# A change to a kernel

A Trainium2 kernel in raw Bass. Each change is traced through the code before it is run; then its result is given, and at the end why.

## The inputs

From the reference program:

~~~python
D_MODEL = 1024
BATCH = 1
SEQ = 512
DEPTH = 1
DEC_BATCH = 8
DEC_SEQ = 1
PAST_LEN = 4096
PAGE_SIZE = 128
N_META = 16
MIX_WIDTH = D_MODEL
SSM_WIDTH = MIX_WIDTH // 2
CONV_WIDTH = MIX_WIDTH - SSM_WIDTH
SSM_GROUP_CH = 16
SSM_GROUPS = SSM_WIDTH // SSM_GROUP_CH
SSM_STATE = 64
CONV_HEADS = 8
CONV_HEAD_DIM = CONV_WIDTH // CONV_HEADS
CONV_K = 3
N_EXPERTS = 32
TOP_K = 4
D_FF = D_MODEL
SWIGLU_LIMIT = 7.0
SWIGLU_ALPHA = 1.702
MOE_BLOCK = 128
EPS = 1e-5
DT_MIN = 1e-3
DT_MAX = 1e-1
kernel_name = "hymba_s5_shortconv_moe_step"
~~~

The reference program's inputs, by name, type and shape:

~~~text
x_prompt: float32 [1, 512, 1024]
x_sample: float32 [8, 1, 1024]
state_ssm_re: float32 [1, 8, 32, 64]
state_ssm_im: float32 [1, 8, 32, 64]
state_conv: float32 [1, 8, 2, 512]
meta_tokens: float32 [16, 1024]
norm_mix: float32 [1, 1024]
w_in: float32 [1, 1024, 2048]
ssm_a_re: float32 [1, 32, 64]
ssm_a_im: float32 [1, 32, 64]
ssm_log_dt: float32 [1, 32]
ssm_b_re: float32 [1, 32, 64, 16]
ssm_b_im: float32 [1, 32, 64, 16]
ssm_c_re: float32 [1, 32, 16, 64]
ssm_c_im: float32 [1, 32, 16, 64]
ssm_d: float32 [1, 512]
w_glu: float32 [1, 512, 512]
b_glu: float32 [1, 512]
conv_w: float32 [1, 3, 512]
norm_out_ssm: float32 [1, 512]
norm_out_conv: float32 [1, 512]
w_out: float32 [1, 1024, 1024]
norm_ffn: float32 [1, 1024]
w_router: float32 [1, 1024, 32]
b_router: float32 [1, 32]
w_gate_up: float32 [1, 32, 1024, 2048]
b_gate_up: float32 [1, 32, 2048]
w_down: float32 [1, 32, 1024, 1024]
b_down: float32 [1, 32, 1024]
norm_final: float32 [1024]
~~~

## The kernel

This version passes the check below. Parts that the changes do not touch are left out, as marked.

~~~python
import math
from contextlib import ExitStack
import concourse.bass as bass
from concourse import mybir
F32 = mybir.dt.float32
F32R = mybir.dt.float32r
BF16 = mybir.dt.bfloat16
I32 = mybir.dt.int32
U32 = mybir.dt.uint32
ALU = mybir.AluOpType
ACT = mybir.ActivationFunctionType
AX_X = mybir.AxisListType.X
P = 128
D = 1024
KD = D // P
NMETA, SEQ, NDEC = 16, 512, 8
NPROMPT = NMETA + SEQ
TOK = NPROMPT + NDEC
# ... lines 19 to 21 left out
MT = W // P
GROUPS, GCH, NS = 32, 16, 64
GP = GROUPS // 2
# ... lines 25 to 29 left out
E = 32
# ... lines 31 to 33 left out
LIMIT = 7.0
ALPHA = 1.702
# ... lines 36 to 52 stand in the diff
NOVER = TOK * TOPK // Q_SLOTS + 1
Q_TILES = TOK // Q_SLOTS + 1
# ... lines 55 to 57 left out
SLOTS = 6
MISS = 4096.0
# ... lines 60 to 71 left out
def hybrid_step(nc, a, out):
    scratch = {
        "u": nc.dram_tensor("u_shuffle", [W, CH, YC], F32).ap(),
        "hf": nc.dram_tensor("ffn_in", [TOK, D], F32).ap(),
        "acc": nc.dram_tensor("token_sums", [TOK, D], F32).ap(),
        "bias": nc.dram_tensor("bias_rows", [E, 4, 3, 512], BF16).ap(),
    }
    with ExitStack() as ctx:
        def sb(stack, name, shape, dt=F32):
            return stack.enter_context(nc.sbuf_tensor(name, shape, dt))
        def sem(name):
            return ctx.enter_context(nc.semaphore(name))
        bank = [ctx.enter_context(nc.psum_tensor(f"bank{i}", [P, 512], F32)) for i in range(8)]
        keep = {
            "x": sb(ctx, "x", [P, NT, D]),
            "ident": sb(ctx, "ident", [P, P]),
            "ones": sb(ctx, "ones_col", [P, 1]),
            "conv_ss": sb(ctx, "conv_ss", [P, NT]),
            "pcol": sb(ctx, "pcol", [P, PC]),
                "ring_lo": sb(ctx, "ring_lo", [P, 16, 1024]),
        }
        with ExitStack() as st:
# ... lines 94 to 100 left out
            with ExitStack() as s2:
# ... lines 102 to 104 left out
                landed = keep["landed"]
                experts(nc, a, out, scratch, s2, sb, sem, bank, keep, mid, tables, landed)
def mixer(nc, a, out, scratch, stack, sb, sem, bank, keep, mid):
    def buf(name, shape, dt=F32):
        return sb(stack, name, shape, dt)
    x, ident = keep["x"], keep["ident"]
# ... lines 111 to 145 left out
    FIRST = ((0, 2), (2, 3), (3, NT))
# ... lines 147 to 172 left out
    NM, CW, NOS, NOC, DS, BG = 0, 8, 20, 24, 28, 32
# ... lines 174 to 180 left out
    x_in = [sem(f"m_x_in{i}") for i in range(NT)]
# ... lines 182 to 632 left out
        def done(ins):
            count[0] += 1
            ins.then_inc(dve_step, 1)
            dve.wait_ge(dve_step, count[0])
# ... lines 637 to 695 left out
        mag, rho, kk, r, hh, h2, sn, vs, t0, t1, cs, er, ei, er2, ei2, nr, den, cr, ci = (sm[:, i, :] for i in range(19))
        are, aim, dre, dim = (par[:, i, :] for i in range(4))
        BIG = 12582912.0
# ... lines 699 to 779 left out
        def wide(v):
            return v.rearrange("p (g t h) -> p g t h", g=GP, t=CH)
# ... lines 782 to 908 left out
def loop_tables(stack, sb):
    return {
        "rank": sb(stack, "rank", [P, NT, E]),
        "slotval": sb(stack, "slotval", [P, NT, E, 2, 3], BF16),
        "iota_s": sb(stack, "iota_s", [P, P]),
        "iota_h": sb(stack, "iota_h", [P, P]),
        "iota_q": sb(stack, "iota_q", [P, P]),
        "one_b": sb(stack, "one_b", [P, 1], BF16),
        "bias": sb(stack, "bias", [P, 512], BF16),
# ... lines 918 to 920 left out
        "spare": sb(stack, "spare", [P, 1]),
        "zero": sb(stack, "zero", [P, 1]),
        "full": sb(stack, "full", [P, 1]),
# ... lines 924 to 933 stand in the diff
        src = a["w_gate_up"][0].rearrange("e (p k) n -> e p k n", p=P)[e, :, 2 * j:2 * j + 2, :]
        dst = keep["ring_lo"][:, 4 * j:4 * j + 4, :].rearrange("p (k u) n -> p k (u n)", k=2)
# ... lines 936 to 940 left out
def bias_load(eng, scratch, tb, e, c):
    return eng.dma_start(tb["bias"][32 * c:32 * c + 3, :], scratch["bias"][e, c])
def bias_load_small(eng, scratch, rows_b, e, c):
    src = scratch["bias"].rearrange("e (f h) r (u n) -> e h u r f n", f=2, u=2)[e, c // 2, c % 2]
    return eng.dma_start(rows_b[32 * c:32 * c + 3, :].rearrange("r (f n) -> r f n", f=2), src)
# ... lines 946 to 949 left out
def router(nc, a, scratch, stack, sb, sem, bank, keep, mid, tb):
    def buf(name, shape, dt=F32):
        return sb(stack, name, shape, dt)
    x, ident = keep["x"], keep["ident"]
    ymix, cmix, w_out = mid["ymix"], mid["cmix"], mid["w_out"]
    xg, onehot = loop_views(mid)[0], loop_views(mid)[1]
    sq = buf("sq", [P, MT, TOK])
    gffn = buf("gffn", [P, D])
    hf = buf("hf", [P, 2, D])
# ... lines 959 to 962 left out
    tri = buf("tri", [P, P], BF16)
    mixv = buf("mixv", [P, 3, 2 * NT])
    row = buf("row", [P, 5, NT])
    lg = buf("lg", [P, NT, E])
    top = buf("top", [P, NT, 8])
# ... lines 968 to 973 stand in the diff
    gate = buf("gate", [P, NT, E])
# ... lines 975 to 982 left out
    tokv = buf("tokv", [P, NT])
# ... lines 984 to 989 stand in the diff
    pos_rank_i = buf("pos_rank_i", [P, NPOS], I32)
    pos_rank = buf("pos_rank", [P, NPOS])
    order_row = buf("order_row", [E, E])
# ... lines 993 to 997 left out
    by_size = buf("by_size", [E, 1])
    at_pos = buf("at_pos", [E, NPOS], BF16)
    cap = buf("cap", [E, 2])
    left_over = buf("left_over", [E, 1])
    tiles_in = buf("tiles_in", [E, Q_TILES])
    extra = buf("extra", [E, 1])
    extra_b = buf("extra_b", [E, 1], BF16)
    before = buf("before", [E, 1])
# ... lines 1006 to 1015 left out
    keep["landed"] = [sem(f"landed{j}") for j in range(LOADS)]
    keep["loop"] = {n: sem("e_" + n) for n in "onehot idx x_in xT_psum x_hi x_lo w_hi w_lo sel_psum bias_used".split()}
    e = keep["loop"]
    keep["rest"] = {"onehot": (s["consts"], 1), "sel_psum": (s["first_psum"], 1), "sel": (s["mix_var"], 1), "row": (s["mix_root"], 1),
                    "idx": (s["wr"], 1), "x_in": (sem("rest_x_in"), 0), "xT": (s["count_psum"], 1), "x_s": (s["xg_clear"], 1),
                    "sums": (s["upto_psum"], 1), "clip": (s["extra"], 1), "sig": (s["tabs"], 1), "h": (s["held"], 1),
                    "hT": (s["rank_psum"], NT), "h_s": (s["exp"], NT), "y_psum": (s["x_var"], NT), "y_sb": (s["x_root"], NT),
                    "stored": (sem("rest_stored"), 0), "used": (s["mask"], NT), "bias": (s["wr_in"], 32)}
# ... lines 1024 to 1027 left out
    bias_in, bias_in0 = keep["spent"]["bias_in"]
    acc_set, acc_set0 = keep["spent"]["acc_set"]
    bdn_in, bdn_in0 = keep["spent"]["bdn_in"]
    keep["bd_added"] = sem("bd_added")
# ... lines 1032 to 1042 stand in the diff
        if q == 0:
            o = 32 * (2 * h + c)
# ... lines 1045 to 1047 left out
    def _(sp):
        sp.dma_start(w_r[:], a["w_router"][0].rearrange("(k p) e -> p k e", p=P)).then_inc(s["wr_in"], 16)
        sp.dma_start(b_r[:], a["b_router"].to_broadcast([P, E])).then_inc(s["wr_in"], 16)
# ... lines 1051 to 1055 left out
        for q, i in enumerate(TILES):
            if q == Q:
                sp.wait_ge(s["mm"], 4 * Q + 3)
                for j in (4, 5):
                    weight_load(sp, a, keep, mid, 0, j).then_inc(keep["landed"][j], 16)
            sp.wait_ge(s["x_new"], 2 * q + 2)
            sp.dma_start(scratch["acc"][i * P:i * P + rows(i), :], x[0:rows(i), i, :]).then_inc(acc_set, 16)
            sp.wait_ge(s["hf"], q + 1)
# ... lines 1064 to 1070 stand in the diff
        sp.wait_ge(e["x_in"], 16)
        for j in range(6, LOADS):
            weight_load(sp, a, keep, mid, 0, j).then_inc(keep["landed"][j], 16)
    @block.gpsimd
    def _(pool):
        g = nc.gpsimd
        steps = [0]
        def done(ins):
            steps[0] += 1
# ... lines 1080 to 1094 stand in the diff
            pool.dma_start(bq[c * E:(c + 1) * E, :], a["b_gate_up"][0][:, c * 512:(c + 1) * 512]).then_inc(s["bias_in"], 16)
        done(g.memset(tb["one_b"][:], 1.0))
        pool.wait_ge(s["bias_in"], 64)
# ... lines 1098 to 1103 left out
        for c in range(4):
            pool.dma_start(scratch["bias"][:, c], bparts[c * E:(c + 1) * E]).then_inc(s["bias_set"], 16)
        pool.wait_ge(s["bias_set"], 16 * 4)
        pool.wait_ge(s["mm"], 4 * NT)
        g.memset(xg, 0.0).then_inc(s["xg_clear"], 1)
        pool.wait_ge(s["xg_clear"], 1)
# ... lines 1110 to 1117 stand in the diff
        def near_rsqrt(out, half, v, signal):
            count[0] += 1
# ... lines 1120 to 1122 left out
        def take_xT(q):
            n = rows(TILES[q])
            act.wait_ge(s["xT_psum"], q + 1)
# ... lines 1126 to 1182 left out
        act.wait_ge(s["hf"], NT)
# ... lines 1184 to 1189 left out
        act.wait_ge(s["gT_psum"], 2)
# ... lines 1191 to 1203 stand in the diff
            i, n = TILES[0], rows(TILES[0])
# ... lines 1205 to 1303 left out
        nc.tensor.transpose(bank[3][:, 0:P], gate4[:, Q].rearrange("p c e -> p (c e)"), ident[:]).then_inc(s["gT_psum"], 1)
# ... lines 1305 to 1313 left out
        for i in range(NT):
            last = nc.tensor.matmul(bank[6][:, 208:214], onehot[:, i, :], tb["slotval"][:, i, 0, :, :].rearrange("p b c -> p (b c)"),
# ... lines 1316 to 1329 stand in the diff
    def _(dve):
        v = nc.vector
        steps = [0]
        def done(ins):
            steps[0] += 1
            ins.then_inc(s["step"], 1)
            dve.wait_ge(s["step"], steps[0])
# ... lines 1337 to 1352 left out
        v.tensor_reduce(fold[:], ident[:].rearrange("p (c e) -> p e c", c=P // E), AX_X, ALU.add)
        dve.wait_ge(s["mix_root"], 1)
        done(newton(mixv[:, 0], mixv[:, 1], mixv[:, 2]))
# ... lines 1356 to 1386 stand in the diff
            dve.wait_ge(s["mm"], 4 * q + 2 * h + 1)
# ... lines 1388 to 1390 left out
        def variance(q):
            i, n = TILES[q], rows(TILES[q])
            dve.wait_ge(s["xsq"], 2 * q + 2)
            v.tensor_scalar(row[0:n, 2, i:i + 1], row[0:n, 0, i:i + 1], row[0:n, 1, i:i + 1], EPS, ALU.add, ALU.add).then_inc(s["x_var"], 1)
# ... lines 1395 to 1406 left out
        def pick_experts(q):
# ... lines 1408 to 1421 left out
                v.tensor_reduce(mask_b[:, i, :], eqk[:], AX_X, ALU.max).then_inc(s["mask"], 1)
# ... lines 1423 to 1429 stand in the diff
            dve.wait_ge(s["mask"], q + 1)
# ... lines 1431 to 1450 left out
        def positions():
# ... lines 1452 to 1454 left out
            done(v.scalar_tensor_tensor(out=key_col[:], in0=bank[6][0:E, 240:241], scalar=float(E), in1=order_col[:], op0=ALU.mult, op1=ALU.add))
            done(v.tensor_scalar(larger[:], key_row[:], key_col[:, 0:1], None, ALU.is_gt))
            done(v.tensor_reduce(by_size[:], larger[:], AX_X, ALU.add))
# ... lines 1458 to 1471 stand in the diff
            v.tensor_copy(tb["pos_i"][:], bank[7][:, 200:200 + NPOS])
            done(v.tensor_copy(before[:], bank[7][0:E, NT * E + 1:NT * E + 2]))
            v.tensor_scalar(begun[:], nth[0:E, 0:NB], before[:, 0:1], None, ALU.is_ge)
            v.tensor_tensor(first_b[:], cap[:, 0:1], before[:], ALU.subtract)
            done(v.tensor_tensor(upto[:], before[:], extra[:], ALU.add))
            v.scalar_tensor_tensor(out=held[:], in0=nth[0:E, 0:NB], scalar=upto[:, 0:1], in1=begun[:], op0=ALU.is_lt, op1=ALU.mult).then_inc(s["held"], 1)
            dve.wait_ge(e["sel_psum"], 1)
            v.tensor_copy(tb["over_i"][:, 0, :], bank[6][:, 256:256 + NB])
# ... lines 1480 to 1494 stand in the diff
        dve.wait_ge(s["wr_in"], 32)
        v.tensor_tensor(w_r[:], w_r[:], keep["pcol"][:, PC_NF:PC_NF + KD].unsqueeze(2).to_broadcast([P, KD, E]), ALU.mult).then_inc(s["wr"], 1)
# ... lines 1497 to 1522 left out
        dve.wait_ge(s["ranked"], NT)
# ... lines 1524 to 1530 stand in the diff
    def buf(name, shape, dt=F32):
# ... lines 1532 to 1543 stand in the diff
    xg, onehot = loop_views(mid)
    yo = yflat[:, D:2 * D]
    g_sb, u_sb, h_sb = (cflat[:, c * 512:(c + 1) * 512] for c in range(3))
    idx_next, zero = tb["idx_next"], tb["zero"]
    sel = buf("sel", [P, 2])
# ... lines 1549 to 1563 left out
    x_in = keep["x_in"]
    t = {n: v[0] for n, v in keep["spent"].items()}
    t0 = {n: v[1] for n, v in keep["spent"].items()}
# ... lines 1567 to 1578 left out
    def raw(j):
        if j < 16:
            k, half = SWEEP[j]
# ... lines 1582 to 1592 stand in the diff
        more = more_blocks(eng) if more is None else more
# ... lines 1594 to 1600 left out
    def expert_at(eng, q):
        return eng.value_load(tb["pos_i"][0:1, bass.ds(q, 1)], min_val=0, max_val=E - 1)
    @block.sync
    def _(sp):
# ... lines 1605 to 1612 left out
        def load_behind_wide(e, q, lq, small=False):
            (bias_rows_small if small else bias_rows)(e, q)
            for j in range(LOADS):
                sp.wait_ge(s["w_lo"], UNITS * lq + (4, 8, 14, 16, 18, 20, 22, 24)[j])
                weight_load(sp, a, keep, mid, e, j).then_inc(landed[j], 16)
        def load_behind_small(e, q, sq, small=False):
            (bias_rows_small if small else bias_rows)(e, q)
            for j in range(LOADS):
                sp.wait_ge(t["s_used"], t0["s_used"] + LOADS * sq + (j + 1))
                weight_load(sp, a, keep, mid, e, j).then_inc(landed[j], 16)
        def load_behind_rest(e, q, lq):
            bias_rows_small(e, q)
            for j in range(LOADS):
                sp.wait_ge(s["w_lo"], UNITS * lq + (4, 8, 14, 16, 18, 20, 22, 24)[j])
                if j % 4 < 3:
                    sp.wait_ge(r["used"], r0["used"] + 3 * (j // 4) + j % 4 + 1)
                else:
# ... lines 1630 to 1637 stand in the diff
            load_behind_wide(expert_at(sp, q + 2), q + 2, i + WIDES[run], not extra)
        with sp.Fori(0, PAIRS[0] - 1) as i:
# ... lines 1640 to 1676 left out
    def _(pool):
        pool.sem_inc(s["y_out"], 1)
        def gather(q, parts=1):
            pool.wait_ge(s["idx"], q + 1)
            pool.sem_inc(t["turns"], 1)
            nc.gpsimd.indirect_dma_start(xg[:, 0:D // parts], None, row_parts["hf", parts],
                                         bass.IndirectOffsetOnAxis(ap=idx_next[:, 0:1].bitcast(U32), axis=0),
                                         bounds_check=parts * TOK - 1, oob_is_err=False).then_inc(s["x_in"], 16)
        def scatter(q, side, parts=1):
            pool.wait_ge(s["y_sb"], q + 1)
            pool.sem_inc(t["turns"], 1)
            nc.gpsimd.indirect_dma_start(row_parts["acc", parts], bass.IndirectOffsetOnAxis(ap=row_cur[:, side:side + 1].bitcast(U32), axis=0),
                                         yo[:, 0:D // parts], None, bounds_check=parts * TOK - 1, oob_is_err=False,
                                         compute_op=ALU.add).then_inc(s["y_stored"], 16)
# ... lines 1691 to 1693 left out
        def gather_rest():
            pool.wait_ge(r["idx"], r0["idx"] + 1)
            pool.sem_inc(t["turns"], 1)
            nc.gpsimd.indirect_dma_start(x_rest, None, row_parts["hf", 4],
                                         bass.IndirectOffsetOnAxis(ap=rest_idx[:, 0:1].bitcast(U32), axis=0),
                                         bounds_check=4 * TOK - 1, oob_is_err=False).then_inc(r["x_in"], 16)
        def scatter_rest():
            pool.wait_ge(r["y_sb"], r0["y_sb"] + 1)
            pool.sem_inc(t["turns"], 1)
            nc.gpsimd.indirect_dma_start(row_parts["acc", 4], bass.IndirectOffsetOnAxis(ap=rest_idx[:, 0:1].bitcast(U32), axis=0),
                                         y_rest, None, bounds_check=4 * TOK - 1, oob_is_err=False,
# ... lines 1705 to 1710 left out
        def add_bias(q):
            i = TILES[q]
            pool.wait_ge(keep["bd_sb"], 2 * (q + 1))
            pool.dma_start(scratch["acc"][i * P:i * P + rows(i), :], keep["x"][0:rows(i), i, :], accum_op=ALU.add).then_inc(keep["bd_added"], 16)
        for q in range(3):
            add_bias(q)
        gather(1)
# ... lines 1718 to 1724 stand in the diff
        def pair(run, i, side, next_parts=2):
            q = RUNS[run] + 2 * i
            gather(q + 1)
            added(q - 1)
            scatter(q, side, 2)
# ... lines 1730 to 1736 stand in the diff
        added(FIRST_EXTRA - 1)
        scatter(FIRST_EXTRA, 0)
# ... lines 1739 to 1772 left out
    def _(act):
        def split(loads, lq, j, first=False):
            if j >= 16 and j % 2 == 0:
                act.wait_ge(landed[j // 2 - 4], 16 * loads)
            elif j < 16 and SWEEP[j][1] == 0 and SWEEP[j][0] % 2 == 0:
                act.wait_ge(landed[SWEEP[j][0] // 2], 16 * loads)
            if not first:
                act.wait_ge(s["w_used"], UNITS * lq + (j + 1 - SLOTS))
            nc.scalar.activation(high(j), raw(j), ACT.Copy).then_inc(s["w_hi"], 1)
# ... lines 1782 to 1807 left out
        def wide(q, side, lq, next_parts, loads):
            for j in range(SLOTS, UNITS):
                if j == 17:
                    gated(q, lq, 0)
                elif j == 20:
                    take_h(q, 0)
                elif j == 21:
                    gated(q, lq, 1)
                elif j == 23:
                    take_h(q, 1)
                split(loads, lq, j)
            if next_parts == 4:
                take_x_quarter(q + 1)
            elif next_parts == 2:
                take_x_small(q + 1)
            else:
                split(loads + 1, lq + 1, 0)
                take_x(q + 1)
                for j in range(1, SLOTS):
                    split(loads + 1, lq + 1, j)
            act.wait_ge(s["w_used"], UNITS * lq + UNITS)
            take_y(q, side, [4, 5], [512, 512])
# ... lines 1830 to 1838 left out
        def wide_with_rest(q, side, lq, loads):
# ... lines 1840 to 1856 left out
            take_y(q, side, [4, 5], [512, 512])
# ... lines 1858 to 1864 stand in the diff
                else:
                    act.wait_ge(t["s_used"], t0["s_used"] + LOADS * sq + 4)
                c = slice(256 * half, 256 * half + 256)
# ... lines 1868 to 1884 stand in the diff
            act.wait_ge(s["hT_psum"], 2 * q + 2)
            nc.scalar.activation(h_s[:, 0:2, :].rearrange("p j t -> p (j t)"), turned[:, 0:256], ACT.Copy).then_inc(s["h_hi"], 2)
        def quarter(q, sq, side=0):
            quarter_hidden(q, sq, bank[5])
            act.wait_ge(t["s_used"], t0["s_used"] + LOADS * sq + LOADS)
# ... lines 1890 to 1904 stand in the diff
        with act.Fori(0, PAIRS[1]) as i:
            pair(1, i, 1)
# ... lines 1907 to 1935 left out
    def _(pe):
# ... lines 1937 to 1976 left out
                last = nc.tensor.matmul(bank[b][:], tb["one_b"][32 * c:32 * c + 3, 0:1].to_broadcast([3, P]),
                                        tb["bias"][32 * c:32 * c + 3, :], start=True, stop=False)
# ... lines 1979 to 1983 left out
                last = nc.tensor.matmul(bank[0][32 * c:32 * c + 32, :], tb["one_b"][32 * c:32 * c + 3, 0:1].to_broadcast([3, 32]),
                                        tb["bias"][32 * c:32 * c + 3, :], start=True, stop=False)
# ... lines 1986 to 1990 left out
                nc.tensor.matmul(bank[7][32 * c:32 * c + 32, :], tb["one_b"][32 * c:32 * c + 3, 0:1].to_broadcast([3, 32]),
                                 bias_rest[32 * c:32 * c + 3, :], start=True, stop=False)
# ... lines 1993 to 1996 left out
                last = nc.tensor.matmul(bank[2 * half][64 * u:64 * u + 64, :], tb["one_b"][32 * c:32 * c + 3, 0:1].to_broadcast([3, 64]),
                                        tb["bias"][32 * c:32 * c + 3, :], start=True, stop=False)
            last.then_inc(s["bias_used"], 1)
        def wide(q, lq, e_next, next_parts):
            pe.wait_ge(s["x_lo"], lq + 1)
            for j in range(UNITS):
                if j == 6:
                    select(e_next, q + 1)
                if j == 14:
                    h_transposes(q, 0)
                if j == 16:
                    pe.wait_ge(s["h_lo"], 2 * lq + 1)
                    pe.wait_ge(s["y_free"], q + 1)
                if j == 18:
                    pe.wait_ge(s["idx"], q + 2)
                    h_transposes(q, 1)
                if j == 20:
                    pe.wait_ge(s["h_lo"], 2 * lq + 2)
                    x_transposes(q + 1, next_parts)
                    {1: set_bias, 2: set_bias_small, 4: set_bias_quarter}[next_parts](q + 1)
                products(lq, j)
# ... lines 2018 to 2111 left out
        def quarter(q, sq, loads, e_next, warm=False):
# ... lines 2113 to 2130 left out
        def small(q, sq, loads, e_next, with_rest=False):
            pe.wait_ge(t["x_s"], t0["x_s"] + sq + 1)
            for k, half in SWEEP:
                if half == 0 and k % 2 == 0:
                    pe.wait_ge(landed[k // 2], 16 * loads)
                if half == 1 and k == 7:
                    pe.wait_ge(s["y_free"], q + 1)
                    small_h_transposes(q, 0)
                small_gate_up(sq, half, k)
                if half == 0 and k == 1:
                    select(e_next, q + 1)
                if with_rest and half == 0 and k == 3:
                    select_rest(e_next)
            pe.wait_ge(s["h_hi"], 2 * q + 1)
            for k in range(KD):
                if k % 2 == 0:
                    pe.wait_ge(landed[4 + k // 2], 16 * loads)
                if k == 3:
                    small_h_transposes(q, 1)
                if k == 4:
                    pe.wait_ge(s["h_hi"], 2 * q + 2)
                    pe.wait_ge(s["idx"], q + 2)
                    x_transposes(q + 1, 1)
                    set_bias(q + 1)
                    if with_rest:
                        rest_x_transposes()
                small_down(k)
# ... lines 2158 to 2170 stand in the diff
        with pe.Fori(0, PAIRS[1]) as i:
            pair(1, i)
# ... lines 2173 to 2186 left out
    def _(dve):
# ... lines 2188 to 2195 left out
            v.tensor_reduce(sel[:], bank[b][:, 0:6].rearrange("p (a c) -> p a c", a=2), AX_X, ALU.add).then_inc(t["sel"], 1)
            dve.wait_ge(t["sel"], t0["sel"] + q + 1)
            if parts > 1:
                v.tensor_scalar(row_f[:], sel[:, 0:1], MISS, tb["spare"][:, 0:1], ALU.add, ALU.min).then_inc(t["row"], 1)
            else:
                v.tensor_scalar(idx_next[:], sel[:, 0:1], MISS, tb["spare"][:, 0:1], ALU.add, ALU.min).then_inc(s["idx"], 1)
        def part_row(sq, parts):
            dve.wait_ge(t["row"], t0["row"] + sq + 1)
            v.tensor_scalar(idx_next[:], row_f[:], float(parts), tb["upper" if parts == 2 else "quarter"][:, 0:1], ALU.mult, ALU.add).then_inc(s["idx"], 1)
# ... lines 2205 to 2208 left out
        def split(lq, j):
            dve.wait_ge(s["w_hi"], UNITS * lq + (j + 1))
            v.tensor_tensor(low(j), raw(j), high(j).bitcast(F32), ALU.subtract).then_inc(s["w_lo"], 1)
# ... lines 2212 to 2235 left out
        def next_slots(q, side, parts, sq, blocks_back=2, b=7):
            if blocks_back == 1:
                dve.wait_ge(s["y_out"], q + 1)
            elif blocks_back == 2:
                dve.wait_ge(s["y_out"], q)
            keep_slots(q, side)
            take_slots(q + 1, parts, b)
            if parts > 1:
                part_row(sq, parts)
        def wide(q, side, lq, e_next, next_parts, next_sq=None, blocks_back=2):
            pick(e_next, zero[:, 0:1], next_parts)
            for j in range(SLOTS, UNITS):
                if j == 11:
                    next_slots(q, side, next_parts, next_sq, blocks_back)
                elif j == 17:
                    swiglu(q, lq, 0)
                elif j == 20:
                    take_h(q, 0)
                elif j == 21:
                    swiglu(q, lq, 1)
                elif j == 23:
                    take_h(q, 1)
                split(lq, j)
            if next_parts == 1:
                split(lq + 1, 0)
                take_x(lq + 1)
                for j in range(1, SLOTS):
                    split(lq + 1, j)
        def rest_slots(e):
            v.scalar_tensor_tensor(out=onehot, in0=tb["rank"][:, :, bass.ds(e, 1)].to_broadcast([P, NT, P]), scalar=tb["full"][:, 0:1],
                                   in1=tb["iota_q"][:].unsqueeze(1).to_broadcast([P, NT, P]),
                                   op0=ALU.subtract, op1=ALU.is_equal).then_inc(r["onehot"], 1)
            dve.wait_ge(r["sel_psum"], r0["sel_psum"] + 1)
            v.tensor_reduce(rest_sel[:], bank[7][:, 8:14].rearrange("p (a c) -> p a c", a=2), AX_X, ALU.add).then_inc(r["sel"], 1)
            dve.wait_ge(r["sel"], r0["sel"] + 1)
# ... lines 2271 to 2279 stand in the diff
            small_swiglu(q, 1)
            split(lq, 0)
            split(lq, 1)
            take_x(lq)
            for j in range(2, SLOTS):
                split(lq, j)
# ... lines 2286 to 2314 left out
        def quarter(q, sq, e_next, base):
            pick(e_next, base, 4)
            quarter_swiglu(q)
            next_slots(q, 0, 4, sq + 1, blocks_back=1)
        def over(b):
# ... lines 2320 to 2334 stand in the diff
        with dve.Fori(0, PAIRS[1]) as i:
            pair(1, i, 1)
# ... lines 2337 to 2349 left out
        def done(ins):
            count[0] += 1
            ins.then_inc(t["step"], 1)
            dve.wait_ge(t["step"], t0["step"] + count[0])
# ... lines 2354 to 2389 left out
~~~

## The check

Each version is built for the chip and then run in the instruction-level simulator with its race detector on. The run must end, and the outputs must be finite and agree with the reference within bounds. A version can fail by a data race, a semaphore race, a deadlock, NaN or inf, wrong values, a read of memory that it has not written, or a refusal by the build. The simulator fills memory that was never written with NaN and refuses most reads of bytes that still belong to an earlier tile.

## Change 1, to the kernel above

~~~diff
--- before.py
+++ after.py
@@ -36,17 +36,17 @@
 GATE_MAX = LIMIT / (1.0 + math.exp(-ALPHA * LIMIT))
 S_SLOTS = P // 2
 Q_SLOTS = P // 4
-PAIRS = (3, 3, 3, 3)
-FIRST_EXTRA = 2 + 2 * PAIRS[0]
+PAIRS = (4, 3, 3, 3)
+FIRST_EXTRA = 2 * PAIRS[0]
 TOP = FIRST_EXTRA + 2 + 2 * PAIRS[1]
 SECOND_EXTRA = TOP + 1 + 2 * PAIRS[2]
 FINAL = SECOND_EXTRA + 2 + 2 * PAIRS[3]
 NPOS = FINAL + 1
-SMALL_RANK = sum(PAIRS) + 5
+SMALL_RANK = sum(PAIRS) + 4
 QUARTER_RANK = E - 2
-RUNS = (2, FIRST_EXTRA + 1, TOP + 1, SECOND_EXTRA + 1)
+RUNS = (0, FIRST_EXTRA + 1, TOP + 1, SECOND_EXTRA + 1)
 SMALLS = (0, PAIRS[0], PAIRS[0] + PAIRS[1] + 1, PAIRS[0] + PAIRS[1] + PAIRS[2] + 1)
-WIDES = (2, PAIRS[0] + 3, PAIRS[0] + PAIRS[1] + 4, PAIRS[0] + PAIRS[1] + PAIRS[2] + 5)
+WIDES = (0, PAIRS[0] + 1, PAIRS[0] + PAIRS[1] + 2, PAIRS[0] + PAIRS[1] + PAIRS[2] + 3)
 TOP_WIDE, BEFORE_TOP = WIDES[2] - 1, SMALLS[2] - 1
 LAST_SMALL = sum(PAIRS) + 2
 REST_AFTER = {0: 0, 1: 1, 4: 2, 5: 3, 8: 4, 9: 5, 10: 6, 11: 7}
@@ -924,10 +924,7 @@
         "upper": sb(stack, "upper", [P, 1]),
         "quarter": sb(stack, "quarter", [P, 1]),
         "idx_next": sb(stack, "idx_next", [P, 1], I32),
-        "x_hi": sb(stack, "x_hi", [P, KD, P], F32R),
-        "x_lo": sb(stack, "x_lo", [P, KD, P], F32R),
-        "w_hi0": sb(stack, "w_hi0", [P, 1, 1024], F32R),
-        "w_lo0": sb(stack, "w_lo0", [P, 1, 1024], F32R),
+        "x_s": sb(stack, "x_s", [P, MT, P]),
     }
 def weight_load(eng, a, keep, mid, e, j):
     if j < 4:
@@ -968,6 +965,7 @@
     topi = buf("topi", [P, NT, 8], U32)
     topf = buf("topf", [P, NT, 8])
     iota_i = buf("iota_i", [P, P], I32)
+    iota_c = buf("iota_c", [P, P])
     eqk = buf("eqk", [P, E, TOPK])
     mask_b = buf("mask_b", [P, NT, E], BF16)
     some = buf("some", [P, E])
@@ -984,6 +982,7 @@
     tok_i = buf("tok_i", [P, NT], I32)
     valid = buf("valid", [P, 1])
     sel0 = buf("sel0", [P, 1])
+    row0 = buf("row0", [P, 1])
     bq = buf("bq", [P, 512])
     bparts = buf("bparts", [P, 3, 512], BF16)
     count = buf("count", [E, 1])
@@ -1032,11 +1031,11 @@
     keep["tiles"] = TILES
     BD_BANK = [1, 2, 3, 4, 5, 0, 1, 2, 3, 5]
     BD_AFTER = {6: 1, 7: 2, 9: 5}
-    XT_BANK = (4, 7)
+    x_small = keep["spent"]["x_s"][0]
+    row_in, row_in0 = keep["spent"]["row"]
     RT = 1.0 / math.sqrt(D)
     NB = NOVER + 1
     BIG = 2.0 ** 20
-    unit0 = keep["ring_lo"][:, :, :].rearrange("p (k u) (f n) -> p k u f n", k=KD, f=2)[:, 0, :, 0, :]
     block = stack.enter_context(nc.Block())
     def w_out_psum(q, h, c):
         n = rows(TILES[q])
@@ -1064,7 +1063,7 @@
             sp.dma_start(scratch["hf"][i * P:i * P + rows(i), :], hf[0:rows(i), q % 2, :]).then_inc(hf_stored[q % 2], 16)
         sp.wait_ge(s["bias_set"], 16 * 4)
         for c in range(4):
-            bias_load(sp, scratch, tb, 0, c).then_inc(bias_in, 16)
+            bias_load_small(sp, scratch, tb["bias"], 0, c).then_inc(bias_in, 16)
         for c in range(2):
             sp.wait_ge(hf_stored[c], 16 * len(range(c, NT, 2)))
         sp.wait_ge(acc_set, acc_set0 + 16 * NT)
@@ -1080,15 +1079,16 @@
             ins.then_inc(s["pool_step"], 1)
             pool.wait_ge(s["pool_step"], steps[0])
         g.iota(iota_i[:], pattern=[[1, P]], base=0, channel_multiplier=0)
-        g.iota(pos_rank_i[:, 0:2], pattern=[[2, 2]], base=0, channel_multiplier=0)
         for run, n in enumerate(PAIRS):
             pairs = pos_rank_i[:, RUNS[run]:RUNS[run] + 2 * n].rearrange("p (i a) -> p a i", a=2)
-            g.iota(pairs[:, 0], pattern=[[1, n]], base=SMALL_RANK + SMALLS[run], channel_multiplier=0)
-            g.iota(pairs[:, 1], pattern=[[1, n]], base=WIDES[run] + 1 - run // 2, channel_multiplier=0)
-        g.iota(pos_rank_i[:, FIRST_EXTRA:FIRST_EXTRA + 1], pattern=[[0, 1]], base=WIDES[1], channel_multiplier=0)
-        g.iota(pos_rank_i[:, TOP - 1:TOP], pattern=[[0, 1]], base=SMALL_RANK + BEFORE_TOP, channel_multiplier=0)
+            skip = 1 if run == 0 else 0
+            g.iota(pairs[:, 0, skip:n], pattern=[[1, n - skip]], base=SMALL_RANK - 1 + SMALLS[run] + skip, channel_multiplier=0)
+            g.iota(pairs[:, 1], pattern=[[1, n]], base=WIDES[run] + 2 - run // 2, channel_multiplier=0)
+        g.iota(pos_rank_i[:, FIRST_EXTRA:FIRST_EXTRA + 1], pattern=[[0, 1]], base=WIDES[1] + 1, channel_multiplier=0)
+        g.iota(pos_rank_i[:, TOP - 1:TOP], pattern=[[0, 1]], base=SMALL_RANK - 1 + BEFORE_TOP, channel_multiplier=0)
         g.iota(pos_rank_i[:, TOP:TOP + 1], pattern=[[0, 1]], base=1, channel_multiplier=0)
-        g.iota(pos_rank_i[:, SECOND_EXTRA:SECOND_EXTRA + 1], pattern=[[0, 1]], base=WIDES[3] - 1, channel_multiplier=0)
+        g.iota(pos_rank_i[:, SECOND_EXTRA:SECOND_EXTRA + 1], pattern=[[0, 1]], base=WIDES[3], channel_multiplier=0)
+        g.iota(pos_rank_i[:, 0:1], pattern=[[0, 1]], base=0, channel_multiplier=0)
         g.iota(pos_rank_i[:, FINAL - 1:NPOS], pattern=[[1, 2]], base=E - 2, channel_multiplier=0)
         g.iota(tok_i[:], pattern=[[P, NT]], base=0, channel_multiplier=1).then_inc(s["tabs"], 1)
         for c in range(4):
@@ -1110,8 +1110,9 @@
         for c in range(2):
             pool.wait_ge(hf_stored[c], 16 * len(range(c, NT, 2)))
         pool.wait_ge(e["idx"], 1)
-        g.indirect_dma_start(xg, None, scratch["hf"], bass.IndirectOffsetOnAxis(ap=tb["idx_next"][:, 0:1].bitcast(U32), axis=0),
-                             bounds_check=TOK - 1, oob_is_err=False).then_inc(e["x_in"], 16)
+        g.indirect_dma_start(xg[:, 0:D // 2], None, scratch["hf"].rearrange("t (c d) -> (t c) d", c=2),
+                             bass.IndirectOffsetOnAxis(ap=tb["idx_next"][:, 0:1].bitcast(U32), axis=0),
+                             bounds_check=2 * TOK - 1, oob_is_err=False).then_inc(e["x_in"], 16)
     @block.scalar
     def _(act):
         count = [0]
@@ -1191,13 +1192,10 @@
         nc.scalar.activation(gT[:, Q * P:NT * P], bank[3][:, 0:P], ACT.Copy).then_inc(s["gT"], 1)
         for j in range(5, 2 * Q):
             take_bias(j)
-        act.wait_ge(keep["landed"][0], 16)
-        nc.scalar.activation(tb["w_hi0"][:, 0, :].rearrange("p (u n) -> p u n", u=2), unit0, ACT.Copy).then_inc(e["w_hi"], 1)
         for j in range(2 * Q, 2 * NT):
             take_bias(j)
-        for h in range(2):
-            act.wait_ge(*((s["gT_psum"], 3), (e["xT_psum"], 1))[h])
-            nc.scalar.activation(tb["x_hi"][:, 4 * h:4 * h + 4, :].rearrange("p k t -> p (k t)"), bank[XT_BANK[h]][:], ACT.Copy).then_inc(e["x_hi"], 1)
+        act.wait_ge(e["xT_psum"], 1)
+        nc.scalar.activation(tb["x_s"][:, :, :].rearrange("p j t -> p (j t)"), bank[4][:], ACT.Copy).then_inc(x_small, 1)
     @block.tensor
     def _(pe):
         def project_small():
@@ -1316,14 +1314,14 @@
                                     start=(i == 0), stop=(i == NT - 1))
         last.then_inc(e["sel_psum"], 1)
         pe.wait_ge(e["x_in"], 16)
-        for h in range(2):
-            for k in range(4 * h, 4 * h + 4):
-                last = nc.tensor.transpose(bank[XT_BANK[h]][:, (k % 4) * P:(k % 4 + 1) * P], xg[:, k * P:(k + 1) * P], ident[:])
-            last.then_inc(s["gT_psum"] if h == 0 else e["xT_psum"], 1)
+        for k in range(4):
+            last = nc.tensor.transpose(bank[4][:, k * P:(k + 1) * P], xg[:, k * P:(k + 1) * P], ident[:])
+        last.then_inc(e["xT_psum"], 1)
         pe.wait_ge(keep["bd_sb"], 9)
         pe.wait_ge(bias_in, bias_in0 + 64)
-        for c, b in enumerate((0, 2, 1, 3)):
-            last = nc.tensor.matmul(bank[b][:], tb["one_b"][32 * c:32 * c + 3, 0:1].to_broadcast([3, P]),
+        for c in (0, 2, 1, 3):
+            half, u = c // 2, c % 2
+            last = nc.tensor.matmul(bank[2 * half][64 * u:64 * u + 64, :], tb["one_b"][32 * c:32 * c + 3, 0:1].to_broadcast([3, 64]),
                                     tb["bias"][32 * c:32 * c + 3, :], start=True, stop=False)
         last.then_inc(e["bias_used"], 1)
     @block.vector
@@ -1356,31 +1354,34 @@
         slotval = tb["slotval"]
         def tables():
             dve.wait_ge(s["tabs"], 1)
-            v.tensor_copy(tb["iota_s"][:], iota_i[:])
-            v.tensor_copy(tb["iota_h"][:].rearrange("p (h c) -> p h c", h=2), iota_i[:, 0:S_SLOTS].unsqueeze(1).to_broadcast([P, 2, S_SLOTS]))
+            v.tensor_copy(iota_c[:], iota_i[:])
+            v.tensor_copy(tb["iota_s"][:].rearrange("p (e f b) -> p e f b", e=16, f=2), iota_i[:].rearrange("p (b f e) -> p e f b", e=16, f=2))
+            v.tensor_copy(tb["iota_h"][:].rearrange("p (h a b) -> p h a b", h=2, b=4),
+                          iota_i[:, 0:S_SLOTS].rearrange("p (b a) -> p a b", b=4).unsqueeze(1).to_broadcast([P, 2, S_SLOTS // 4, 4]))
             done(v.tensor_copy(tokv[:], tok_i[:]))
             v.tensor_scalar(valid[:], tokv[:, NT - 1:NT], float(TOK), None, ALU.is_lt)
-            v.tensor_scalar(tri[:], tb["iota_s"][:], tokv[:, 0:1], None, ALU.is_gt)
+            v.tensor_scalar(tri[:], iota_c[:], tokv[:, 0:1], None, ALU.is_gt)
             done(v.memset(slotval[:], 0.0))
             for i in range(NT):
                 v.memset(slotval[:, i, :, 0, 0], i * P - MISS)
             v.memset(tb["zero"][:], 0.0)
             v.memset(tb["full"][:], float(P))
-            v.tensor_copy(tb["iota_q"][:].rearrange("p (c s) -> p c s", c=4), iota_i[:, 0:Q_SLOTS].unsqueeze(1).to_broadcast([P, 4, Q_SLOTS]))
+            v.tensor_copy(tb["iota_q"][:].rearrange("p (c a b) -> p c a b", c=4, b=4),
+                          iota_i[:, 0:Q_SLOTS].rearrange("p (b a) -> p a b", b=4).unsqueeze(1).to_broadcast([P, 4, Q_SLOTS // 4, 4]))
             v.tensor_scalar(tb["upper"][:], tokv[:, 0:1], S_SLOTS - 0.5, None, ALU.is_gt)
             v.tensor_scalar(tb["quarter"][:], tokv[:, 0:1], Q_SLOTS - 0.5, None, ALU.is_gt)
             v.tensor_copy(expert_b[:], tokv[0:E, 0:1])
             v.tensor_scalar(order_col[:], tokv[0:E, 0:1], 0.5, BIG, ALU.is_lt, ALU.mult)
-            v.tensor_scalar(order_row[:], tb["iota_s"][0:E, 0:E], 0.5, BIG, ALU.is_lt, ALU.mult)
+            v.tensor_scalar(order_row[:], iota_c[0:E, 0:E], 0.5, BIG, ALU.is_lt, ALU.mult)
             done(v.tensor_copy(pos_rank[:], pos_rank_i[:]))
             for c in (2, 3):
                 done(v.scalar_tensor_tensor(out=tb["quarter"][:], in0=tokv[:, 0:1], scalar=c * Q_SLOTS - 0.5, in1=tb["quarter"][:], op0=ALU.is_gt, op1=ALU.add))
             v.tensor_tensor(order_col[:], order_col[:], tokv[0:E, 0:1], ALU.subtract)
-            v.tensor_tensor(order_row[:], order_row[:], tb["iota_s"][0:E, 0:E], ALU.subtract)
+            v.tensor_tensor(order_row[:], order_row[:], iota_c[0:E, 0:E], ALU.subtract)
             v.tensor_scalar(tb["spare"][:], tokv[:, 0:1], float(TOK), None, ALU.add)
             done(v.tensor_copy(slotval[:, :, :, 0, 1], tokv[:, 0:1].unsqueeze(2).to_broadcast([P, NT, E])))
         rank = tb["rank"]
-        iota_e = tb["iota_s"][:, 0:E]
+        iota_e = iota_c[:, 0:E]
         def residual(q, h):
             i, n = TILES[q], rows(TILES[q])
             xv = x[0:n, i, h * 512:(h + 1) * 512]
@@ -1423,7 +1424,7 @@
             v.tensor_tensor(gate[:, i, :], lg[:, i, :], top[:, i, 0:1].to_broadcast([P, E]), ALU.subtract).then_inc(s["sub"], 1)
         def slot_rows(lo, hi):
             return v.scalar_tensor_tensor(out=onehot[:, lo:hi, :], in0=rank[:, lo:hi, 0:1].to_broadcast([P, hi - lo, P]), scalar=tb["zero"][:, 0:1],
-                                          in1=tb["iota_s"][:].unsqueeze(1).to_broadcast([P, hi - lo, P]), op0=ALU.subtract, op1=ALU.is_equal)
+                                          in1=tb["iota_h"][:].unsqueeze(1).to_broadcast([P, hi - lo, P]), op0=ALU.subtract, op1=ALU.is_equal)
         def take_ranks(q):
             i = TILES[q]
             dve.wait_ge(s["rank_psum"], q + 1)
@@ -1458,14 +1459,15 @@
             v.tensor_scalar(at_pos[:], pos_rank[0:E, :], by_size[:, 0:1], None, ALU.is_equal)
             v.tensor_scalar(cap[:, 0:1], by_size[:], SMALL_RANK - 0.5, float((P - S_SLOTS) // Q_SLOTS), ALU.is_lt, ALU.mult)
             done(v.tensor_scalar(cap[:, 1:2], by_size[:], 1.0, 1.0, ALU.is_equal, ALU.add))
+            v.scalar_tensor_tensor(out=cap[:, 0:1], in0=by_size[:], scalar=0.5, in1=cap[:, 0:1], op0=ALU.is_gt, op1=ALU.mult)
             done(v.scalar_tensor_tensor(out=cap[:, 1:2], in0=by_size[:], scalar=QUARTER_RANK - 0.5, in1=cap[:, 1:2], op0=ALU.is_lt, op1=ALU.add))
             done(v.tensor_tensor(cap[:, 0:1], cap[:, 0:1], cap[:, 1:2], ALU.add))
             done(v.scalar_tensor_tensor(out=left_over[:], in0=cap[:, 0:1], scalar=-float(Q_SLOTS), in1=count[:], op0=ALU.mult, op1=ALU.add))
-            done(v.tensor_scalar(tiles_in[:], tb["iota_s"][0:E, 0:Q_TILES], float(Q_SLOTS), left_over[:, 0:1], ALU.mult, ALU.is_lt))
+            done(v.tensor_scalar(tiles_in[:], iota_c[0:E, 0:Q_TILES], float(Q_SLOTS), left_over[:, 0:1], ALU.mult, ALU.is_lt))
             done(v.tensor_reduce(extra[:], tiles_in[:], AX_X, ALU.add))
             v.tensor_copy(extra_b[:], extra[:]).then_inc(s["extra"], 1)
         def overflow_tables():
-            nth = tb["iota_s"]
+            nth = iota_c
             positions()
             gate_parts(Q)
             dve.wait_ge(s["upto_psum"], 1)
@@ -1480,15 +1482,6 @@
             v.tensor_scalar(tb["over_i"][:, 1, :], bank[6][:, 256 + NB:256 + 2 * NB], 0.5, None, ALU.is_gt)
             done(v.tensor_tensor(over_f[:], bank[6][:, 256 + 2 * NB:256 + 3 * NB], nth[:, 0:NB], ALU.add))
             v.tensor_scalar(tb["over_base"][:], over_f[:], float(Q_SLOTS), None, ALU.mult)
-            dve.wait_ge(e["w_hi"], 1)
-            v.tensor_tensor(tb["w_lo0"][:, 0, :].rearrange("p (u n) -> p u n", u=2), unit0,
-                            tb["w_hi0"][:, 0, :].rearrange("p (u n) -> p u n", u=2).bitcast(F32), ALU.subtract).then_inc(e["w_lo"], 1)
-            for h in range(2):
-                dve.wait_ge(e["x_hi"], h + 1)
-                c = slice(4 * h, 4 * h + 4)
-                last = v.tensor_tensor(tb["x_lo"][:, c, :].rearrange("p k t -> p (k t)"), bank[XT_BANK[h]][:],
-                                       tb["x_hi"][:, c, :].rearrange("p k t -> p (k t)").bitcast(F32), ALU.subtract)
-            last.then_inc(e["x_lo"], 1)
         dve.wait_ge(keep["x_again"], 16 * NT)
         residual(0, 0)
         residual(0, 1)
@@ -1524,7 +1517,9 @@
         slot_rows(TILES[Q], TILES[Q] + 1).then_inc(e["onehot"], 1)
         dve.wait_ge(s["first_psum"], 1)
         done(v.tensor_reduce(sel0[:], bank[6][:, 200:203], AX_X, ALU.add))
-        v.tensor_scalar(tb["idx_next"][:], sel0[:], MISS, tb["spare"][:, 0:1], ALU.add, ALU.min).then_inc(e["idx"], 1)
+        v.tensor_scalar(row0[:], sel0[:], MISS, tb["spare"][:, 0:1], ALU.add, ALU.min).then_inc(row_in, 1)
+        dve.wait_ge(row_in, row_in0 + 1)
+        v.tensor_scalar(tb["idx_next"][:], row0[:], 2.0, tb["upper"][:, 0:1], ALU.mult, ALU.add).then_inc(e["idx"], 1)
         gates(Q)
         overflow_tables()
 def experts(nc, a, out, scratch, stack, sb, sem, bank, keep, mid, tb, landed):
@@ -1532,12 +1527,13 @@
         return sb(stack, name, shape, dt)
     ident = keep["ident"]
     ring_lo, ring_hi = keep["ring_lo"], mid["w_out"]
-    w_hi = buf("w_hi", [P, SLOTS - 1, 1024], F32R)
-    w_lo = buf("w_lo", [P, SLOTS - 1, 1024], F32R)
-    x_hi, x_lo = tb["x_hi"], tb["x_lo"]
+    w_hi = buf("w_hi", [P, SLOTS, 1024], F32R)
+    w_lo = buf("w_lo", [P, SLOTS, 1024], F32R)
+    x_hi = buf("x_hi", [P, KD, P], F32R)
+    x_lo = buf("x_lo", [P, KD, P], F32R)
     h_hi = buf("h_hi", [P, KD, P], F32R)
     h_lo = buf("h_lo", [P, KD, P], F32R)
-    x_s = buf("x_s", [P, MT, P])
+    x_s = tb["x_s"]
     h_s = buf("h_s", [P, MT, P])
     yflat = mid["ymix"][:, :, :].rearrange("p m t -> p (m t)")
     cflat = mid["cmix"][:, :, :].rearrange("p m t -> p (m t)")
@@ -1582,11 +1578,9 @@
             return gu[:, k, :, half, :]
         return ring_hi[:, j - 16, :].rearrange("p (u n) -> p u n", u=2)
     def high(j):
-        slot = j % SLOTS
-        return (tb["w_hi0"][:, 0, :] if slot == 0 else w_hi[:, slot - 1, :]).rearrange("p (u n) -> p u n", u=2)
+        return w_hi[:, j % SLOTS, :].rearrange("p (u n) -> p u n", u=2)
     def low(j):
-        slot = j % SLOTS
-        return (tb["w_lo0"][:, 0, :] if slot == 0 else w_lo[:, slot - 1, :]).rearrange("p (u n) -> p u n", u=2)
+        return w_lo[:, j % SLOTS, :].rearrange("p (u n) -> p u n", u=2)
     def more_blocks(eng):
         return eng.value_load(tb["over_i"][0:1, 1, 0:1], min_val=0, max_val=1)
     def overflow(eng, work, more=None):
@@ -1630,8 +1624,6 @@
                     done = ("sums", "y_psum")[j // 4]
                     sp.wait_ge(r[done], r0[done] + 1)
                 weight_load(sp, a, keep, mid, e, j).then_inc(landed[j], 16)
-        load_behind_wide(expert_at(sp, 1), 1, 0)
-        load_behind_wide(expert_at(sp, 2), 2, 1, True)
         def pair_loads(run, i, extra=False):
             q = RUNS[run] + 2 * i
             load_behind_small(expert_at(sp, q + 1), q + 1, i + SMALLS[run])
@@ -1718,7 +1710,7 @@
         for q in range(3, NT):
             add_bias(q)
         pool.wait_ge(keep["bd_added"], 16 * NT)
-        scatter(0, 0)
+        scatter(0, 0, 2)
         gather(2, 2)
         added(0)
         scatter(1, 1)
@@ -1730,7 +1722,7 @@
             gather(q + 2, next_parts)
             added(q)
             scatter(q + 1, 1 - side)
-        with pool.Fori(0, PAIRS[0] - 1) as i:
+        with pool.Fori(1, PAIRS[0] - 1) as i:
             pair(0, i, 0)
         pair(0, PAIRS[0] - 1, 0, 1)
         gather(FIRST_EXTRA + 1, 2)
@@ -1858,7 +1850,7 @@
         def take_x_rest():
             act.wait_ge(r["xT"], r0["xT"] + 1)
             nc.scalar.activation(xs_rest[:, :, :].rearrange("p j t -> p (j t)"), bank[5][:, 0:256], ACT.Copy).then_inc(r["x_s"], 1)
-        def small(q, side, sq, loads, lq, with_rest=False):
+        def small(q, side, sq, loads, lq, with_rest=False, first=False):
             for half in range(2):
                 if half == 0:
                     act.wait_ge(t["s_first"], t0["s_first"] + sq + 1)
@@ -1868,17 +1860,17 @@
                 nc.scalar.activation(g_sb[:, c], bank[2 * half][:, 0:256], ACT.Gelu_apprx_sigmoid).then_inc(s["sig"], 1)
                 act.wait_ge(s["hT_psum"], 2 * q + half + 1)
                 nc.scalar.activation(h_s[:, 2 * half:2 * half + 2, :].rearrange("p j t -> p (j t)"), bank[5][:, c], ACT.Copy).then_inc(s["h_hi"], 1)
-            split(loads + 1, lq, 0)
-            split(loads + 1, lq, 1)
+            split(loads + 1, lq, 0, first)
+            split(loads + 1, lq, 1, first)
             take_x(q + 1)
-            split(loads + 1, lq, 2)
-            split(loads + 1, lq, 3)
+            split(loads + 1, lq, 2, first)
+            split(loads + 1, lq, 3, first)
             if with_rest:
                 take_x_rest()
             act.wait_ge(t["s_used"], t0["s_used"] + LOADS * sq + LOADS)
             take_y(q, side, [4], [512])
-            split(loads + 1, lq, 4)
-            split(loads + 1, lq, 5)
+            split(loads + 1, lq, 4, first)
+            split(loads + 1, lq, 5, first)
         def quarter_hidden(q, sq, turned):
             act.wait_ge(t["s_used"], t0["s_used"] + LOADS * sq + 4)
             nc.scalar.activation(g_sb[:, 0:256], bank[0][:, 0:256], ACT.Gelu_apprx_sigmoid).then_inc(s["sig"], 2)
@@ -1890,15 +1882,13 @@
             take_y(q, side, [4], [256])
             take_x_quarter(q + 1)
         act.sem_inc(s["y_free"], 1)
-        for j in range(1, SLOTS):
-            split(1, 0, j, first=True)
-        wide(0, 0, 0, 1, 1)
-        wide(1, 1, 1, 2, 2)
         def pair(run, i, side, next_parts=2):
             q = RUNS[run] + 2 * i
             small(q, side, i + SMALLS[run], q + 1, i + WIDES[run])
             wide(q + 1, 1 - side, i + WIDES[run], next_parts, q + 2)
-        with act.Fori(0, PAIRS[0] - 1) as i:
+        small(0, 0, 0, 1, 0, first=True)
+        wide(1, 1, 0, 2, 2)
+        with act.Fori(1, PAIRS[0] - 1) as i:
             pair(0, i, 0)
         pair(0, PAIRS[0] - 1, 0, 1)
         wide(FIRST_EXTRA, 0, WIDES[1] - 1, 2, FIRST_EXTRA + 1)
@@ -2158,13 +2148,12 @@
         def over(b):
             set_bias_quarter(b + NPOS)
             quarter(b + NPOS, b + (LAST_SMALL + 1), b + (NPOS + 1), over_expert(pe, b + 1))
-        wide(0, 0, expert_at(pe, 1), 1)
-        wide(1, 1, expert_at(pe, 2), 2)
         def pair(run, i, next_parts=2):
             q = RUNS[run] + 2 * i
             small(q, i + SMALLS[run], q + 1, expert_at(pe, q + 1))
             wide(q + 1, i + WIDES[run], expert_at(pe, q + 2), next_parts)
-        with pe.Fori(0, PAIRS[0] - 1) as i:
+        pair(0, 0)
+        with pe.Fori(1, PAIRS[0] - 1) as i:
             pair(0, i)
         pair(0, PAIRS[0] - 1, 1)
         wide(FIRST_EXTRA, WIDES[1] - 1, expert_at(pe, FIRST_EXTRA + 1), 2)
@@ -2271,9 +2260,9 @@
             v.tensor_scalar(rest_row[:], rest_sel[:, 0:1], MISS, tb["spare"][:, 0:1], ALU.add, ALU.min).then_inc(r["row"], 1)
             dve.wait_ge(r["row"], r0["row"] + 1)
             v.tensor_scalar(rest_idx[:], rest_row[:], 4.0, tb["quarter"][:, 0:1], ALU.mult, ALU.add).then_inc(r["idx"], 1)
-        def small(q, side, lq, e_next, with_rest=False):
+        def small(q, side, lq, e_next, with_rest=False, blocks_back=2):
             pick(e_next, zero[:, 0:1], 1)
-            next_slots(q, side, 1, None)
+            next_slots(q, side, 1, None, blocks_back)
             if with_rest:
                 rest_slots(e_next)
             small_swiglu(q, 0)
@@ -2320,15 +2309,14 @@
             quarter(b + NPOS, b + (LAST_SMALL + 1), over_expert(dve, b + 1), tb["over_base"][:, bass.ds(b + 1, 1)])
         dve.wait_ge(s["sel_psum"], 1)
         v.tensor_reduce(sel[:], bank[6][:, 208:214].rearrange("p (a c) -> p a c", a=2), AX_X, ALU.add).then_inc(t["sel"], 1)
-        for j in range(1, SLOTS):
-            split(0, j)
-        wide(0, 0, 0, expert_at(dve, 1), 1, blocks_back=0)
-        wide(1, 1, 1, expert_at(dve, 2), 2, 0)
         def pair(run, i, side, next_parts=2):
             q = RUNS[run] + 2 * i
             small(q, side, i + WIDES[run], expert_at(dve, q + 1))
             wide(q + 1, 1 - side, i + WIDES[run], expert_at(dve, q + 2), next_parts, i + (SMALLS[run] + 1))
-        with dve.Fori(0, PAIRS[0] - 1) as i:
+        dve.wait_ge(t["sel"], t0["sel"] + 1)
+        small(0, 0, 0, expert_at(dve, 1), blocks_back=0)
+        wide(1, 1, 0, expert_at(dve, 2), 2, SMALLS[0] + 1)
+        with dve.Fori(1, PAIRS[0] - 1) as i:
             pair(0, i, 0)
         pair(0, PAIRS[0] - 1, 0, 1)
         wide(FIRST_EXTRA, 0, WIDES[1] - 1, expert_at(dve, FIRST_EXTRA + 1), 2, SMALLS[1])
~~~

### Trace

1. Hunks, in order.
 - Constants: `PAIRS` (4,3,3,3), `FIRST_EXTRA`, `SMALL_RANK`, `RUNS`, `WIDES`.
 - `loop_tables`: `x_hi`, `x_lo`, `w_hi0`, `w_lo0` leave; `x_s` enters.
 - Router buffers `iota_c`, `row0`; handles `x_small`, `row_in`.
 - SP: `bias_load_small` for expert 0.
 - Pool: `pos_rank_i` iotas; half-row gather into `xg[:, 0:512]`.
 - ACT: one copy of bank 4 to `x_s`. PE: four transposes to bank 4; bias into banks 0 and 2.
 - DVE: permuted `iota_s`, `iota_h`, `iota_q`; `iota_c` for plain counts; `cap`; `row0` then `idx_next`; first splits removed.
 - `experts`: `w_hi`/`w_lo` of `SLOTS`; block 0 is small on every engine; loops start at 1.

2. Constants. `FIRST_EXTRA` = 8, `TOP` = 16, `SECOND_EXTRA` = 23, `FINAL` = 31, `NPOS` = 32, all as before. `SMALL_RANK` = 17. `SMALLS` = (0,4,8,11), `WIDES` = (0,5,9,13), `LAST_SMALL` = 15. Smalls number 0-3, 4-6, 7, 8-10, 11-13, then quarters 14 and 15. Wides number 0-3, 4 (`WIDES[1] - 1`), 5-7, 8, 9-11, 12, 13-15. No gap appears.

3. Do positions cover every rank once?
 - Position 0 holds rank 0; 2, 4, 6 hold 17-19; 1, 3, 5, 7 hold 2-5; 8 holds 6.
 - 9, 11, 13 hold 20-22; 10, 12, 14 hold 7-9; 15 holds 16+7 = 23; 16 holds 1.
 - 17, 19, 21 hold 24-26; 18, 20, 22 hold 10-12; 23 holds 13.
 - 24, 26, 28 hold 27-29; 25, 27, 29 hold 14-16; 30 and 31 hold 30 and 31.
 The result is a permutation of 0..31. The `skip` slice leaves element 0 to its own iota, and the last iota still carries `tabs`.

4. Capacity. Rank 0 now runs with 64 slots. `cap[:, 0:1]` is 2 for ranks below 17, multiplied by `by_size > 0.5`, so 0 for rank 0; `cap[:, 1:2]` is 1+0+1. The total is 2 quarters = 64. Rank 2 has 4, rank 1 has 5 (with the rest), rank 17 has 2. The new in-place op follows a `done` that covers the first write of `cap[:, 0:1]`, and the next `done` covers it before the add. A 65th token of expert 0 therefore goes to an overflow tile.

5. Permuted slots. `iota_s` column e*8+f*4+b takes b*32+f*16+e: 128 distinct values. `iota_h` column h*64+a*4+b takes b*16+a, 0..63 in each half. `iota_q` takes b*8+a, 0..31 in each quarter. `upper` and `quarter` depend only on the partition's half or quarter, so row and part still match. Patterns are partition plus three free dimensions from SBUF. Printed users needing plain order (`tri`, `order_row`, `iota_e`, `tiles_in`, `nth`) now read `iota_c`, written before the `done` on `tokv`. Omitted router lines could still name `iota_s`; they are not visible.

6. First gather. `slot_rows` compares with `iota_h`, so partitions t and 64+t select one token. `row0` is the token or p+536; `row_in` is waited at `row_in0 + 1`; `idx_next` = 2*row+upper. A missing slot gives at least 1072 > `2 * TOK - 1` = 1071 and is skipped, leaving the zeros from `g.memset(xg, 0.0)`. The destination is 512 wide, matching the view. `upper` was closed by the last `done` in `tables`.

7. Transposes. PE waits `x_in` 16, fills all 512 columns of bank 4, then raises `xT_psum` to 1. ACT waits for it and copies everything to `x_s`, raising `x_small`. PE `small` waits `t0["x_s"] + 0 + 1`. No half of `x_s` is unwritten. `xT_psum` ends at 1 as before. `gT_psum` now stops at 2, and the printed ACT wait is for 2; the wait for 3 went with its copy. Bank 4 was written after the same `x_in` wait before.

8. Bias. Four small loads give 64 on `bias_in`. The matmuls use the form of the printed small bias: `bank[2 * half][64 * u:64 * u + 64, :]`, c = 2*half+u. Could `start=True` of u=1 clear u=0? The Trainium skill's PSUM page puts the zero region at bank × written quadrants; 0-63 and 64-127 are separate. `bd_sb` 9 covers bias pieces 0 to 8, including j=5 (bank 0) and j=7 (bank 2). `bias_used` is 1 as before.

9. Space. Tables lose 16384 bytes per partition and gain 2048; router adds about 516. Experts gain 8192 for the two extra slots and 8192 for `x_hi`/`x_lo`, and lose 2048 of `x_s`. The expert-time net is zero, so this hunk cannot exhaust SBUF there.

10. Block 0 in `experts`.
 - DVE reduces `sel`, now waits `t["sel"]` at `t0["sel"] + 1`, then `pick(e1)` and `next_slots(0, 0, 1, None, 0)`: no `y_out` wait, none needed, since no scatter has yet read `row_cur`.
 - PE needs `landed` 16 (loads=1), selects at k=1, so DVE gets its sum; `y_free` is 1 from ACT's `sem_inc`.
 - ACT does the two halves, then splits with `loads + 1` = 2, landed 32. SP's `pair_loads(0, 0)` loads expert 1 behind `s_used` at `t0["s_used"]` + 1..8. PE's `s_used` does not need those splits, so no cycle.
 - `x_transposes(1, 1)` needs gather(1), which needs idx 2 from DVE's early `next_slots`. Pool's preceding `add_bias` waits rest on `bd_sb` from the router.

11. Counters with the router's `w_hi`, `w_lo`, `x_hi`, `x_lo` increments gone. Small 0 now makes splits 0-5 and `take_x(0)`; wide lq=0 makes 6-23, total 24, so `w_lo` 24 for the last load is reached. PE wide(1) waits `x_lo` 1. `first` skips waits for j+1-6 ≤ 0 only.

12. Row counts. Router gives one `row`; wide(1) has next_sq 1 and waits t0+2; i=1 and i=2 give 3 and 4; i=3 has next_parts 1, none. `FIRST_EXTRA` passes `SMALLS[1]` = 4 and waits t0+5: exactly its own increment.

13. Pool. `scatter(0, 0, 2)`, `gather(2, 2)`, `added(0)`, `scatter(1, 1)` equal the tail of `pair` for i=0; loops then run i=1,2 and i=3 separately. SP keeps `Fori(0, PAIRS[0] - 1)`, now `Fori(0, 3)`, whose i=0 replaces the two removed loads. Bodies agree across engines, loads being q+1 and q+2.

14. Bank 6 is read by DVE for `sel` ahead of everything else in its queue. Small writes banks 0, 2, 5, 4, the select in 7 and the next bias in banks 0 to 3; later transposes depend on h, hence on DVE work after that read. No printed conflict remains.

15. Forecast. The riskiest new access is PE's first read of `x_s` in small 0; the wait on `t["x_s"]`, raised by ACT's copy, closes it. The remaining doubt is omitted lines that might use `iota_s` in plain order or a removed count. No printed fault stands, so the version should pass.

Verdict before the run: it passes the check (chance of passing: 84 in 100).

### Result

The version passed the check. It also gave the right result on a Trainium2 chip.

## Why change 1 passed

A near version failed with a data race:

~~~text
RaceCondition: Single-core race (core 0)
WRITE(pos_rank_i) without proper synchronization with prior op WRITE(pos_rank_i) which is Pool instruction #64, but this WRITE is only synchronized with Pool instructions through #61.
Prior Instruction I-1657 :  PL Iota out=[dt.int32@pos_rank_i_set:[[32, 128], [2, 4]]] pattern=[[1, 4]] base=16 channel_multiplier=0 
Current Instruction I-1669 :  PL Iota out=[dt.int32@pos_rank_i_set:[[32, 128], [1, 1]]] pattern=[[0, 1]] base=0 channel_multiplier=0 
~~~

From that version to this one:

~~~diff
--- before.py
+++ after.py
@@ -1082,5 +1082,6 @@
         for run, n in enumerate(PAIRS):
             pairs = pos_rank_i[:, RUNS[run]:RUNS[run] + 2 * n].rearrange("p (i a) -> p a i", a=2)
-            g.iota(pairs[:, 0], pattern=[[1, n]], base=SMALL_RANK - 1 + SMALLS[run], channel_multiplier=0)
+            skip = 1 if run == 0 else 0
+            g.iota(pairs[:, 0, skip:n], pattern=[[1, n - skip]], base=SMALL_RANK - 1 + SMALLS[run] + skip, channel_multiplier=0)
             g.iota(pairs[:, 1], pattern=[[1, n]], base=WIDES[run] + 2 - run // 2, channel_multiplier=0)
         g.iota(pos_rank_i[:, FIRST_EXTRA:FIRST_EXTRA + 1], pattern=[[0, 1]], base=WIDES[1] + 1, channel_multiplier=0)
@@ -2313,4 +2314,5 @@
             small(q, side, i + WIDES[run], expert_at(dve, q + 1))
             wide(q + 1, 1 - side, i + WIDES[run], expert_at(dve, q + 2), next_parts, i + (SMALLS[run] + 1))
+        dve.wait_ge(t["sel"], t0["sel"] + 1)
         small(0, 0, 0, expert_at(dve, 1), blocks_back=0)
         wide(1, 1, 0, expert_at(dve, 2), 2, SMALLS[0] + 1)
~~~

Change 1 sets `RUNS` to start at 0, so run 0's strided iota over `pairs[:, 0]` would cover positions 0, 2, 4, 6, while position 0 needs rank 0 from its own iota, `pos_rank_i[:, 0:1]`. The line that keeps this right is `skip = 1 if run == 0 else 0`, with the slice `skip:n`: run 0 then writes only 2, 4, 6, and element 0 has a single writer.

The near version had no `skip`; it also lacked `dve.wait_ge(t["sel"], t0["sel"] + 1)`, a DVE wait that the message does not concern. Its message names the pair: I-1657, an iota with output step and count `[2, 4]` and base 16, which is `SMALL_RANK - 1 + SMALLS[0]` = 17 - 1 + 0, and I-1669, output `[1, 1]`, base 0. They share element 0 of every partition, and the later write was synchronized with Pool only through #61 while the earlier was #64.

The rule comes from the message: Pool program order alone does not order two overlapping writes. The GPSIMD page supports it in part, saying consecutive Pool instructions are no barrier between cores. Both iotas start at partition 0, so the same core serves the same partitions; whether a chip would be harmed is not run.

The kernel before the change started run 0 at position 2, with `pos_rank_i[:, 0:2]` separate, so the two ranges never met. In the passing version all position ranges, 0 through 31, are disjoint.

The trace in hindsight. The forecast was right. Step 3 decided it: its list gives each position one writer, and it notes that the `skip` slice "leaves element 0 to its own iota". It treated this as a question of rank values and never said that two unsynchronized Pool writes to element 0 would be a race; step 15 named `x_s` as the riskiest access instead. Steps 5, 7 and 11 rest partly on left-out lines: other readers of `iota_s`, the remaining `gT_psum` increments, the bodies of `take_x`. The pass settles, for the simulator's check, the doubt that such a reader of `iota_s` breaks the result; the chip result was stated separately as right.

To carry over. When a change moves a strided Pool write so that its range reaches an element another Pool instruction also writes, list the elements each one covers and require them to be disjoint or separated by a semaphore wait or an explicit drain, because the checker does not accept Pool program order between them.
